# A change to a kernel

A Trainium2 kernel in Tile. Each change is traced through the code before it is run; then its result is given, and at the end why.

## The reference

~~~python
import jax, jax.numpy as jnp
from jax import lax
import numpy as np
D_MODEL = 1024
BATCH = 1
SEQ = 512
DEPTH = 2
N_MIXERS = 2
GLA_HEADS = 4
GLA_KEY_DIM = D_MODEL // 2
GLA_VAL_DIM = D_MODEL
GLA_HEAD_K = GLA_KEY_DIM // GLA_HEADS
GLA_HEAD_V = GLA_VAL_DIM // GLA_HEADS
GLA_GATE_RANK = 16
GLA_GATE_TAU = 16.0
GLA_CHUNK = 64
GLA_IN_DIM = 2 * GLA_KEY_DIM + 2 * GLA_VAL_DIM + GLA_GATE_RANK
SC_WIDTH = D_MODEL
CONV_WIDTH = 3
D_FF = ((8 * D_MODEL // 3 + 255) // 256) * 256
N_GLA = (DEPTH + 1) // 2
N_SC = DEPTH // 2
RMS_EPS = 1e-6
kernel_name = "hybrid_gla_shortconv_convffn"
def rmsnorm(x, g):
    x32 = x.astype(jnp.float32)
    y = x32 * lax.rsqrt(jnp.mean(x32 * x32, axis=-1, keepdims=True) + RMS_EPS)
    return y.astype(x.dtype) * g
def causal_dwconv(x, w):
    T = x.shape[1]
    K = w.shape[1]
    xp = jnp.pad(x, ((0, 0), (K - 1, 0), (0, 0)))
    y = xp[:, 0:T] * w[:, 0]
    for j in range(1, K):
        y = y + xp[:, j:j + T] * w[:, j]
    return y
def to_chunks(t, n_heads, head_dim):
    B, T, _ = t.shape
    n = T // GLA_CHUNK
    return t.reshape(B, n, GLA_CHUNK, n_heads, head_dim).transpose(0, 3, 1, 2, 4)
def gla_mixer(h, w_in, w_gate_up, b_gate, head_norm_g, w_out):
    B, T, _ = h.shape
    proj = h @ w_in
    s1 = GLA_KEY_DIM
    s2 = 2 * GLA_KEY_DIM
    s3 = s2 + GLA_VAL_DIM
    s4 = s3 + GLA_VAL_DIM
    q, k, v, g, a_low = proj[..., :s1], proj[..., s1:s2], proj[..., s2:s3], proj[..., s3:s4], proj[..., s4:]
    log_a = jax.nn.log_sigmoid((a_low @ w_gate_up + b_gate).astype(jnp.float32)) / GLA_GATE_TAU
    qc = to_chunks(q.astype(jnp.float32) * (GLA_HEAD_K ** -0.5), GLA_HEADS, GLA_HEAD_K)
    kc = to_chunks(k.astype(jnp.float32), GLA_HEADS, GLA_HEAD_K)
    vc = to_chunks(v.astype(jnp.float32), GLA_HEADS, GLA_HEAD_V)
    lc = to_chunks(log_a, GLA_HEADS, GLA_HEAD_K)
    bcum = jnp.cumsum(lc, axis=3)
    b_last = bcum[..., -1, :]
    q_in = qc * jnp.exp(bcum)
    k_in = kc * jnp.exp(-bcum)
    mask = jnp.tril(jnp.ones((GLA_CHUNK, GLA_CHUNK), dtype=bool))
    scores = jnp.where(mask, jnp.einsum('bhncd,bhnsd->bhncs', q_in, k_in), 0.0)
    o_intra = jnp.einsum('bhncs,bhnse->bhnce', scores, vc)
    k_dec = kc * jnp.exp(b_last[..., None, :] - bcum)
    chunk_kv = jnp.einsum('bhncd,bhnce->bhnde', k_dec, vc)
    def step(S, inp):
        q_n, kv_n, dec_n = inp
        o_n = jnp.einsum('bhcd,bhde->bhce', q_n, S)
        S = dec_n[..., None] * S + kv_n
        return S, o_n
    S0 = jnp.zeros((B, GLA_HEADS, GLA_HEAD_K, GLA_HEAD_V), jnp.float32)
    xs = (q_in.transpose(2, 0, 1, 3, 4), chunk_kv.transpose(2, 0, 1, 3, 4), jnp.exp(b_last).transpose(2, 0, 1, 3))
    _, o_inter = lax.scan(step, S0, xs)
    o = o_intra + o_inter.transpose(1, 2, 0, 3, 4)
    o = o.transpose(0, 2, 3, 1, 4).reshape(B, T, GLA_HEADS, GLA_HEAD_V)
    o = o * lax.rsqrt(jnp.mean(o * o, axis=-1, keepdims=True) + RMS_EPS)
    o = o.astype(h.dtype) * head_norm_g
    o = o.reshape(B, T, GLA_VAL_DIM) * jax.nn.silu(g)
    return o @ w_out
def short_conv_mixer(h, w_in, conv_w, w_out):
    proj = h @ w_in
    b, c, u = proj[..., :SC_WIDTH], proj[..., SC_WIDTH:2 * SC_WIDTH], proj[..., 2 * SC_WIDTH:]
    y = b * causal_dwconv(c * u, conv_w)
    return y @ w_out
def conv_ffn(h, w_up, conv_w, w_down):
    up = causal_dwconv(h @ w_up, conv_w)
    a, u = up[..., :D_FF], up[..., D_FF:]
    return (jax.nn.silu(a) * u) @ w_down
def setup_inputs(seed: int = 0) -> dict:
    key = jax.random.key(seed)
    ks = jax.random.split(key, 16)
    f32 = jnp.float32
    out_scale = (2.0 * DEPTH) ** -0.5
    nrm = lambda k, shape, s: jax.random.normal(k, shape, f32) * s
    return {
        "x": nrm(ks[0], (BATCH, SEQ, D_MODEL), 1.0),
        "norm_mix_g": 1.0 + nrm(ks[1], (DEPTH, D_MODEL), 0.02),
        "norm_ffn_g": 1.0 + nrm(ks[2], (DEPTH, D_MODEL), 0.02),
        "gla_w_in": nrm(ks[3], (N_GLA, D_MODEL, GLA_IN_DIM), D_MODEL ** -0.5),
        "gla_w_gate_up": nrm(ks[4], (N_GLA, GLA_GATE_RANK, GLA_KEY_DIM), GLA_GATE_RANK ** -0.5),
        "gla_b_gate": nrm(ks[5], (N_GLA, GLA_KEY_DIM), 0.1),
        "gla_head_norm_g": 1.0 + nrm(ks[6], (N_GLA, GLA_HEADS, GLA_HEAD_V), 0.02),
        "gla_w_out": nrm(ks[7], (N_GLA, GLA_VAL_DIM, D_MODEL), GLA_VAL_DIM ** -0.5 * out_scale),
        "sc_w_in": nrm(ks[8], (N_SC, D_MODEL, 3 * SC_WIDTH), D_MODEL ** -0.5),
        "sc_conv_w": nrm(ks[9], (N_SC, SC_WIDTH, CONV_WIDTH), CONV_WIDTH ** -0.5),
        "sc_w_out": nrm(ks[10], (N_SC, SC_WIDTH, D_MODEL), SC_WIDTH ** -0.5 * out_scale),
        "ffn_w_up": nrm(ks[11], (DEPTH, D_MODEL, 2 * D_FF), D_MODEL ** -0.5),
        "ffn_conv_w": nrm(ks[12], (DEPTH, 2 * D_FF, CONV_WIDTH), CONV_WIDTH ** -0.5),
        "ffn_w_down": nrm(ks[13], (DEPTH, D_FF, D_MODEL), D_FF ** -0.5 * out_scale),
        "final_norm_g": 1.0 + nrm(ks[14], (D_MODEL,), 0.02),
    }
def reference(x, norm_mix_g, norm_ffn_g, gla_w_in, gla_w_gate_up, gla_b_gate, gla_head_norm_g, gla_w_out,
              sc_w_in, sc_conv_w, sc_w_out, ffn_w_up, ffn_conv_w, ffn_w_down, final_norm_g):
    for i in range(DEPTH):
        h = rmsnorm(x, norm_mix_g[i])
        j = i // N_MIXERS
        if i % N_MIXERS == 0:
            x = x + gla_mixer(h, gla_w_in[j], gla_w_gate_up[j], gla_b_gate[j], gla_head_norm_g[j], gla_w_out[j])
        else:
            x = x + short_conv_mixer(h, sc_w_in[j], sc_conv_w[j], sc_w_out[j])
        h = rmsnorm(x, norm_ffn_g[i])
        x = x + conv_ffn(h, ffn_w_up[i], ffn_conv_w[i], ffn_w_down[i])
    return rmsnorm(x, final_norm_g)
_drawn_inputs = setup_inputs
def setup_inputs(seed=0):
    import zlib
    import numpy as np
    out = dict(_drawn_inputs(seed))
    spreads = {}
    factors = {'norm_ffn_g': 4.559, 'gla_b_gate': 3.547, 'gla_head_norm_g': 7.6, 'final_norm_g': 2.878}
    for name, (base, spread) in spreads.items():
        noise = np.random.default_rng([zlib.crc32(name.encode()), seed]).standard_normal(out[name].shape)
        drawn = base * np.exp(spread * noise) if base else spread * noise
        out[name] = __import__('jax').numpy.asarray(drawn.astype(out[name].dtype))
    for name, factor in factors.items():
        out[name] = (out[name] * factor).astype(out[name].dtype)
    return out
~~~

## The kernel

This version passes the check below. Lines that stand in the diff are not repeated here, as marked.

~~~python
from contextlib import ExitStack
import numpy as np
import concourse.bass as bass
import concourse.tile as tile
from concourse import mybir
from concourse._compat import with_exitstack
from concourse.masks import make_identity
F32 = mybir.dt.float32
F32R = mybir.dt.float32r
AF = mybir.ActivationFunctionType
ALU = mybir.AluOpType
P = 128
T = 512
D = 1024
KD = D // P
DFF = 2816
NFF = DFF // P
NH = 4
DV = 256
CH = 64
NPAIR = T // P
EPS = 1e-6
UNIT = 1024
DOWN_CUTS = ((0, 8), (8, 16), (16, 22))
@with_exitstack
def trunk_kernel(ctx, tc, xT, w_qk, w_v, w_g, w_al, w_up_gate, b_gate, w_go, w_sc, w_so, w_up, w_dn,
                 vecs, sc_cw, ff_cw, out):
    nc = tc.nc
    V, S, G, PE = nc.vector, nc.scalar, nc.gpsimd, nc.tensor
    const = ctx.enter_context(tc.tile_pool(name="const", bufs=1))
    wraw = ctx.enter_context(tc.tile_pool(name="wraw", bufs=4))
    wsp = ctx.enter_context(tc.tile_pool(name="wsp", bufs=3))
    work = ctx.enter_context(tc.tile_pool(name="work", bufs=2))
    big = ctx.enter_context(tc.tile_pool(name="big", bufs=1))
# ... lines 35 to 110 stand in the diff
        for i, (a, b) in enumerate(terms):
            a, b = (b, a) if w_moving else (a, b)
            PE.matmul(out, lhsT=a, rhs=b, start=first and i == 0, stop=last and i == 2)
    def group(name, xs, nunits=1):
# ... lines 115 to 394 stand in the diff
    a = {k: np.asarray(v) for k, v in inputs.items()}
    lay = np.ascontiguousarray
    def cols(w):
        k, n = w.shape[0] // P, w.shape[1] // P
        return lay(w.reshape(k, P, n, P).transpose(2, 1, 0, 3).reshape(n, P, k * P))
    def per_channel(g):
        return g.reshape(-1, P).T
    wi = a["gla_w_in"][0]
    wv = wi[:, 1024:2048].reshape(4, 2, P, 2, T).transpose(3, 0, 2, 1, 4).reshape(8, P, 1024)
    sc = cols(a["sc_w_in"][0]).reshape(3, KD, P, UNIT).transpose(1, 0, 2, 3).reshape(3 * KD, P, UNIT)
    up = np.stack([cols(w).reshape(2, NFF, P, UNIT).transpose(1, 0, 2, 3).reshape(2 * NFF, P, UNIT)
                   for w in a["ffn_w_up"]])
    vecs = np.concatenate([per_channel(g) for g in (
        a["norm_mix_g"][0], a["norm_ffn_g"][0], a["norm_mix_g"][1], a["norm_ffn_g"][1],
        a["final_norm_g"], a["gla_head_norm_g"][0].reshape(-1))], axis=1)
    ins = {
        "xT": lay(a["x"][0].T).reshape(KD, P, T),
        "w_qk": cols(wi[:, :1024]),
        "w_v": lay(wv),
        "w_g": cols(wi[:, 2048:3072]),
        "w_al": lay(wi[:, 3072:].reshape(KD, P, 16).transpose(1, 0, 2)),
        "w_up_gate": lay(a["gla_w_gate_up"][0]),
        "b_gate": lay(a["gla_b_gate"]),
        "w_go": cols(a["gla_w_out"][0]),
        "w_sc": lay(sc),
        "w_so": cols(a["sc_w_out"][0]),
        "w_up": lay(up),
        "w_dn": np.stack([cols(w) for w in a["ffn_w_down"]]),
        "vecs": lay(vecs),
        "sc_cw": lay(a["sc_conv_w"][0].reshape(KD, P, 3).transpose(1, 0, 2)),
        "ff_cw": lay(a["ffn_conv_w"].reshape(2, 2 * NFF, P, 3).transpose(2, 0, 1, 3)),
    }
    nc = _bacc.Bacc("TRN2", target_bir_lowering=False, num_devices=1)
    arrays, args = {}, []
    for name, arr in ins.items():
        arrays[f"in_{name}"] = arr
        args.append(nc.dram_tensor(f"in_{name}", arr.shape, mybir.dt.from_np(arr.dtype), kind="ExternalInput").ap())
    args.append(nc.dram_tensor("out_0", (KD, P, T), F32, kind="ExternalOutput").ap())
    with tile.TileContext(nc) as tc:
        trunk_kernel(tc, *args)
    r = _run(nc, [arrays], core_ids=[0])
    o = r.results[0]["out_0"]
    return lay(o.reshape(D, T).T).reshape(1, T, D)
~~~

## The check

Each version is built for the chip and then run in the instruction-level simulator with its race detector on. The run must end, and the outputs must be finite and agree with the reference within bounds. A version can fail by a data race, a semaphore race, a deadlock, NaN or inf, wrong values, a read of memory that it has not written, or a refusal by the build. The simulator fills memory that was never written with NaN and refuses most reads of bytes that still belong to an earlier tile. Tile gives a tile its slot at its first write; tiles of one tag take their slots in the order in which the code first writes them, while other ready work may be reordered; a deadlock over slots is found when the kernel is built.

## Change 1, to the kernel above

~~~diff
--- before.py
+++ after.py
@@ -35,76 +35,115 @@
     psp = ctx.enter_context(tc.tile_pool(name="psp", bufs=8, space=bass.MemoryType.PSUM))
     def ps(name):
         return psp.tile([P, T], F32, tag="ps", name=name)
-    def wk(name, shape=(P, T), dt=F32, bufs=2):
-        return work.tile(list(shape), dt, tag=name, name=name, bufs=bufs)
+    def wk(name, shape=(P, T), dt=F32, bufs=2, tag=None):
+        return work.tile(list(shape), dt, tag=tag or name, name=name, bufs=bufs)
     def bt(tag, name, shape=(P, T), dt=F32):
         return big.tile(list(shape), dt, tag=tag, name=name)
-    x = []
-    for k in range(KD):
-        xk = const.tile([P, T], F32, name=f"x{k}")
-        nc.sync.dma_start(xk, xT[k])
-        x.append(xk)
-    vec = const.tile([P, 6 * KD], F32, name="vec")
-    nc.scalar.dma_start(vec, vecs)
-    col = lambda i, k: vec[:, i * KD + k:i * KD + k + 1]
-    alw = const.tile([P, KD, 16], F32, name="alw")
-    nc.scalar.dma_start(alw, w_al)
-    wup = bt("b20h", "wup", (33, T))
-    G.memset(wup, 0.0)
-    nc.scalar.dma_start(wup[0:16, :], w_up_gate)
-    nc.scalar.dma_start(wup[32:33, :], b_gate)
-    sccw = const.tile([P, KD, 3], F32, name="sccw")
-    nc.scalar.dma_start(sccw, sc_cw)
-    ffcw = const.tile([P, 2, 2 * NFF, 3], F32, name="ffcw")
-    nc.scalar.dma_start(ffcw, ff_cw)
-    ident = const.tile([P, P], F32, name="ident")
-    make_identity(nc, ident)
+    epst = const.tile([P, 1], F32, name="epst")
+    G.memset(epst, EPS)
     ones = const.tile([P, P], F32, name="ones")
     G.memset(ones, 1.0)
-    causal = const.tile([P, P], F32, name="causal")
-    G.affine_select(out=causal, in_=ones, compare_op=ALU.is_ge, fill=0.0, base=0,
-                    pattern=[[1, P]], channel_multiplier=-1)
-    tri = const.tile([P, P], F32, name="tri")
-    G.memset(tri, 1.0 / 16.0)
-    G.affine_select(out=tri, in_=tri, compare_op=ALU.is_ge, fill=0.0, base=0,
-                    pattern=[[1, P]], channel_multiplier=-1)
-    G.memset(tri[0:CH, CH:P], 0.0)
-    epst = const.tile([P, 1], F32, name="epst")
-    G.memset(epst, EPS)
+    warm = bt("b21h", "warm", (P, T), F32R)
+    G.memset(warm.bitcast(F32), 0.0)
+    sink = ps("warm")
+    for _ in range(8):
+        PE.matmul(sink, lhsT=warm[:, 0:P], rhs=warm, start=True, stop=True)
+    warm_act = const.tile([P, 1], F32, name="warm_act")
+    S.activation(warm_act, epst, AF.Sqrt)
     class Weights:
-        def __init__(self, units):
-            self.units, self.raw, self.split, self.nl, self.ns = units, {}, {}, 0, 0
+        def __init__(self):
+            self.units, self.raw, self.split, self.hold = [], {}, {}, {}
+            self.nl = self.ns = self.ng = 0
         def load(self):
             if self.nl < len(self.units):
                 src = self.units[self.nl]
                 r = wraw.tile([P, UNIT], F32, tag="wraw", name=f"wr{self.nl}")
                 n = src.shape[1]
-                nc.sync.dma_start(r[:, :n], src)
+                step = UNIT // 2 if self.nl < 2 else UNIT
+                for c in range(0, n, step):
+                    nc.sync.dma_start(r[:, c:min(c + step, n)], src[:, c:min(c + step, n)])
                 self.raw[self.nl] = r[:, :n]
                 self.nl += 1
         def part(self):
             if self.ns < len(self.units):
+                tiles = self.hold.pop(self.ns, lambda: None)()
                 r = self.raw.pop(self.ns)
                 n = r.shape[1]
-                h = wsp.tile([P, UNIT], F32R, tag="wh", name=f"wh{self.ns}")
-                l = wsp.tile([P, UNIT], F32R, tag="wl", name=f"wl{self.ns}")
-                S.copy(h[:, :n], r)
-                V.tensor_sub(l[:, :n], r, h[:, :n].bitcast(F32))
-                self.split[self.ns] = (h[:, :n], l[:, :n])
+                whole = 8 <= self.ns < 16
+                step = UNIT // 2 if self.ns < 2 or tiles else UNIT
+                if not tiles:
+                    h = wsp.tile([P, UNIT], F32R, tag="wh", name=f"wh{self.ns}")
+                    l = wsp.tile([P, UNIT], F32R, tag="wl", name=f"wl{self.ns}")
+                blocks = []
+                for i, c in enumerate(range(0, n, step)):
+                    e = min(c + step, n)
+                    hh, ll = tiles[i] if tiles else (h[:, c:e], l[:, c:e])
+                    hh, ll = hh[:, :e - c], ll[:, :e - c]
+                    S.copy(hh, r[:, c:e])
+                    V.tensor_sub(ll, r[:, c:e], hh.bitcast(F32))
+                    blocks += [(hh[:, b:b + P], ll[:, b:b + P]) for b in range(0, e - c, P)]
+                self.split[self.ns] = (h, l) if whole else blocks
                 self.ns += 1
-        def get(self, i):
+        def take(self):
             self.load()
             self.part()
-            return self.split.pop(i)
-    units = [w_qk[i] for i in range(8)] + [w_v[i] for i in range(8)] + [w_g[i] for i in range(8)]
-    units += [w_go[i] for i in range(8)]
+            self.ng += 1
+            return self.split.pop(self.ng - 1)
+    W = Weights()
+    W.units += [w_qk[i] for i in range(8)] + [w_v[i] for i in range(8)] + [w_g[i] for i in range(8)]
+    W.units += [w_go[i] for i in range(8)]
     def ff_units(l):
         u = [w_up[l, j] for j in range(2 * NFF)]
         return u + [w_dn[l, m][:, a * P:b * P] for m in range(KD) for a, b in DOWN_CUTS]
-    units += ff_units(0) + [w_sc[i] for i in range(3 * KD)] + [w_so[i] for i in range(KD)] + ff_units(1)
-    W = Weights(units)
-    nextu = iter(range(len(units)))
-    take = lambda: W.get(next(nextu))
+    W.units += ff_units(0) + [w_sc[i] for i in range(3 * KD)] + [w_so[i] for i in range(KD)] + ff_units(1)
+    take = W.take
+    vec = const.tile([P, 6 * KD], F32, name="vec")
+    nc.scalar.dma_start(vec, vecs)
+    col = lambda i, k: vec[:, i * KD + k:i * KD + k + 1]
+    x = [const.tile([P, T], F32, name=f"x{k}") for k in range(KD)]
+    alw = const.tile([P, KD, 16], F32, name="alw")
+    nc.sync.dma_start(x[0], xT[0])
+    W.load()
+    nc.sync.dma_start(x[1], xT[1])
+    W.load()
+    nc.sync.dma_start(x[2], xT[2])
+    nc.scalar.dma_start(alw, w_al)
+    for k in range(3, KD):
+        nc.sync.dma_start(x[k], xT[k])
+    W.load()
+    W.load()
+    zraw = bt("b6l", "zraw")
+    G.memset(zraw, 0.0)
+    for g in range(4):
+        nc.scalar.dma_start(zraw[32 * g + 1:32 * g + 17, :], w_up_gate)
+    for g in range(2):
+        nc.scalar.dma_start(zraw[32 * g:32 * g + 1, :], b_gate)
+    sccw = const.tile([P, KD, 3], F32, name="sccw")
+    nc.scalar.dma_start(sccw, sc_cw)
+    ffcw = const.tile([P, 2, 2 * NFF, 3], F32, name="ffcw")
+    nc.scalar.dma_start(ffcw, ff_cw)
+    als = [bt(f"b5{hl}", f"als{hl}", (P, 4, P), F32R) for hl in "hl"]
+    for t in als:
+        G.memset(t.bitcast(F32), 0.0)
+    ident = const.tile([P, P], F32, name="ident")
+    make_identity(nc, ident)
+    onesr = const.tile([P, P], F32R, name="onesr")
+    V.tensor_copy(onesr, ones)
+    causal = const.tile([P, P], F32, name="causal")
+    G.affine_select(out=causal, in_=ones, compare_op=ALU.is_ge, fill=0.0, base=0,
+                    pattern=[[1, P]], channel_multiplier=-1)
+    mid = const.tile([P, P + 1], F32, name="mid")
+    G.memset(mid, 0.0)
+    G.memset(mid[0:CH, 0:CH], -1.0 / 16.0)
+    G.affine_select(out=mid[0:CH, 0:CH], in_=mid[0:CH, 0:CH], compare_op=ALU.is_gt, fill=0.0, base=0,
+                    pattern=[[-1, CH]], channel_multiplier=1)
+    G.memset(mid[CH:P, CH:P], 1.0 / 16.0)
+    G.affine_select(out=mid[CH:P, CH:P], in_=mid[CH:P, CH:P], compare_op=ALU.is_ge, fill=0.0, base=0,
+                    pattern=[[1, CH]], channel_multiplier=-1)
+    G.memset(mid[0:CH, P:P + 1], 1.0 / 16.0)
+    sms = [bt(f"b20{i}", f"sm{i}", (P, NPAIR, P)) for i in "hl"]
+    for t in sms:
+        G.memset(t, 0.0)
     def mm3(out, wparts, xparts, first, last, w_moving=False):
         (wh, wl), (xh, xl) = wparts, xparts
         terms = ((wh, xh), (wh, xl), (wl, xh)) if not w_moving else ((wh, xh), (wl, xh), (wh, xl))
@@ -115,280 +154,376 @@
         out = ps(name)
         k = 0
         for _ in range(nunits):
-            h, l = take()
-            for b in range(h.shape[1] // P):
-                c = slice(b * P, (b + 1) * P)
-                mm3(out, (h[:, c], l[:, c]), xs[k], k == 0, k == len(xs) - 1)
+            for w in take():
+                mm3(out, w, xs[k], k == 0, k == len(xs) - 1)
                 k += 1
         assert k == len(xs)
         return out
-    def split_to(src, hname, lname, pool_tag):
-        h = big.tile([P, T], F32R, tag=f"{pool_tag}h", name=hname)
-        l = big.tile([P, T], F32R, tag=f"{pool_tag}l", name=lname)
+    def split_to(src, name, tag):
+        h = bt(f"{tag}h", f"{name}h", (P, T), F32R)
+        l = bt(f"{tag}l", f"{name}l", (P, T), F32R)
         S.copy(h, src)
         V.tensor_sub(l, src, h.bitcast(F32))
         return h, l
     xparts = [None] * KD
     acc = [None]
-    def norm_in(k, gi):
+    def norm_parts(k, gi):
+        h = bt(f"x{k}h", f"xh{k}", (P, T), F32R)
+        l = bt(f"x{k}l", f"xl{k}", (P, T), F32R)
+        S.activation(h, x[k], AF.Copy, scale=col(gi, k))
+        V.scalar_tensor_tensor(l, x[k], col(gi, k), h.bitcast(F32), op0=ALU.mult, op1=ALU.subtract)
+        xparts[k] = (h, l)
+    def norm_squares(k):
         if k == 0:
             acc[0] = wk("acc", bufs=1)
-        if gi is not None:
-            h = big.tile([P, T], F32R, tag=f"x{k}h", name=f"xh{k}")
-            l = big.tile([P, T], F32R, tag=f"x{k}l", name=f"xl{k}")
-            S.activation(h, x[k], AF.Copy, scale=col(gi, k))
-            V.scalar_tensor_tensor(l, x[k], col(gi, k), h.bitcast(F32), op0=ALU.mult, op1=ALU.subtract)
-            xparts[k] = (h, l)
-        if k == 0:
             S.activation(acc[0], x[k], AF.Square)
         else:
             sq = wk("sq")
             S.activation(sq, x[k], AF.Square)
             V.tensor_add(acc[0], acc[0], sq)
-    def bcast_rows(rt, n):
-        dg = wk("sq", (P, n, P))
-        V.tensor_tensor(dg, ident.unsqueeze(1).to_broadcast([P, n, P]),
-                        rt.unsqueeze(2).to_broadcast([P, n, P]), ALU.mult)
+    def inv_rms(ss, n, cnt, name):
+        rt = wk(name, (P, n))
+        S.activation(rt, ss, AF.Sqrt, bias=epst, scale=1.0 / cnt)
+        V.reciprocal(rt, rt)
+        return rt
+    def token_sums(sq, n=NPAIR):
+        pt = ps("sums")
+        for t in range(n):
+            PE.matmul(pt[:, t:t + 1], lhsT=sq[:, t * P:(t + 1) * P], rhs=ones[:, 0:1], start=True, stop=True)
+        return pt[:, 0:n]
+    def diag_parts(rt):
+        rh = wk("rh", (P, NPAIR), F32R)
+        V.tensor_copy(rh, rt)
+        rl = wk("rl", (P, NPAIR))
+        V.tensor_sub(rl, rt, rh.bitcast(F32))
+        dg = []
+        for part in (rh.bitcast(F32), rl):
+            d = wk("dg", (P, NPAIR, P), F32R, tag="sq")
+            V.tensor_tensor(d, ident.unsqueeze(1).to_broadcast([P, NPAIR, P]),
+                            part.unsqueeze(2).to_broadcast([P, NPAIR, P]), ALU.mult)
+            dg.append(d)
+        return dg
+    def bcast_rows(dg):
         o = ps("rbc")
-        PE.matmul(o, lhsT=ones, rhs=dg.rearrange("p a b -> p (a b)"), start=True, stop=True)
+        for i, d in enumerate(dg):
+            PE.matmul(o, lhsT=onesr, rhs=d.rearrange("p a b -> p (a b)"), start=i == 0, stop=i == 1)
         return o
-    def inv_rms(ss, n, cnt, name):
-        sd = wk(name + "sd", (P, n))
-        S.activation(sd, ss, AF.Sqrt, bias=epst, scale=1.0 / cnt)
-        rt = wk(name + "rt", (P, n))
-        V.reciprocal(rt, sd)
-        return rt
-    def norm_scale():
-        pt = ps("ssq")
-        for t in range(NPAIR):
-            PE.matmul(pt[:, t:t + 1], lhsT=acc[0][:, t * P:(t + 1) * P], rhs=ones[:, 0:1],
-                      start=True, stop=True)
-        rt = inv_rms(pt[:, 0:NPAIR], NPAIR, D, "n")
-        o = bcast_rows(rt, NPAIR)
+    def norm_stats():
+        rt = inv_rms(token_sums(acc[0]), NPAIR, D, "rt")
+        return rt, diag_parts(rt)
+    def norm_rows(dg):
         r = wk("r", bufs=1)
-        S.copy(r, o)
-        return r, rt
+        S.copy(r, bcast_rows(dg))
+        return r
     def conv3(u, cw, name):
         c = wk(name)
         S.activation(c, u, AF.Copy, scale=cw[:, 2:3])
         V.scalar_tensor_tensor(c[:, 1:], u[:, :T - 1], cw[:, 1:2], c[:, 1:], op0=ALU.mult, op1=ALU.add)
         V.scalar_tensor_tensor(c[:, 2:], u[:, :T - 2], cw[:, 0:1], c[:, 2:], op0=ALU.mult, op1=ALU.add)
         return c
-    for _ in range(4):
-        W.load()
-    alh = wsp.tile([P, KD, P], F32R, tag="wh", name="alh")
-    all_ = wsp.tile([P, KD, P], F32R, tag="wl", name="all_")
-    G.memset(alh.bitcast(F32), 0.0)
-    G.memset(all_.bitcast(F32), 0.0)
-    S.copy(alh[:, :, 0:16], alw)
-    V.tensor_sub(all_[:, :, 0:16], alw, alh[:, :, 0:16].bitcast(F32))
-    for k in range(KD):
-        norm_in(k, 0)
-        if k in (2, 4):
-            W.part()
+    norm_parts(0, 0)
+    W.part()
+    norm_parts(1, 0)
+    W.part()
+    for i, t in enumerate(als):
+        ks = slice(4 * i, 4 * i + 4)
+        S.copy(t[:, :, 1:17], alw[:, ks])
+        V.tensor_sub(t[:, :, 97:113], alw[:, ks], t[:, :, 1:17].bitcast(F32))
+        for c in (33, 65):
+            V.tensor_copy(t[:, :, c:c + 16], t[:, :, 1:17].bitcast(F32))
+    for k in range(2, KD):
+        norm_parts(k, 0)
+    wq = [take(), take()]
+    q_ps = [ps("q0"), ps("q1")]
     al_ps = ps("al")
     for k in range(KD):
-        mm3(al_ps, (alh[:, k], all_[:, k]), xparts[k], k == 0, k == KD - 1)
-    q_ps = [group(f"q{h}", xparts) for h in range(2)]
-    r, rt = norm_scale()
-    al = bt("b20l", "al", (33, T))
-    G.memset(al, 1.0)
-    V.tensor_mul(al[0:32, :], al_ps[0:32, :], r[0:32, :])
+        for h in range(2):
+            mm3(q_ps[h], wq[h][k], xparts[k], k == 0, k == KD - 1)
+        for i in range(2):
+            PE.matmul(al_ps, lhsT=als[k // 4][:, k % 4], rhs=xparts[k][i], start=k == 0 and i == 0,
+                      stop=k == KD - 1 and i == 1)
+    for k in range(KD):
+        norm_squares(k)
+    q_ps.append(group("q2", xparts))
+    rt, dg = norm_stats()
+    q_ps.append(group("q3", xparts))
+    r = norm_rows(dg)
+    qs, ks = [], []
+    def key_head(h):
+        kp = group(f"k{h}", xparts)
+        kt = bt(f"b{18 + h // 2}{'hl'[h % 2]}", f"ks{h}")
+        V.tensor_mul(kt, kp, r)
+        ks.append(kt)
+    al = bt("b6h", "al")
+    V.tensor_mul(al, al_ps, r)
+    alr = bt("b21h", "alr", (P, T), F32R)
+    S.copy(alr, al)
+    V.tensor_sub(alr[64:96], al[64:96], alr[64:96].bitcast(F32))
+    for g in range(2):
+        G.memset(alr[32 * g:32 * g + 1].bitcast(F32), 1.0)
+    zw = bt("b21l", "zw", (P, T), F32R)
+    S.copy(zw, zraw)
+    V.tensor_sub(zw[32:64], zraw[32:64], zw[32:64].bitcast(F32))
+    for h in range(NH):
+        qt = bt(f"b{16 + h // 2}{'hl'[h % 2]}", f"qs{h}")
+        V.scalar_tensor_tensor(qt, q_ps[h], float(P) ** -0.5, r, op0=ALU.mult, op1=ALU.mult)
+        qs.append(qt)
+    key_head(0)
     lsig = []
     for t in range(NPAIR):
         z = ps("z")
-        PE.matmul(z, lhsT=al[:, t * P:(t + 1) * P], rhs=wup, start=True, stop=True)
-        za = wk("u", bufs=3)
+        PE.matmul(z, lhsT=alr[:, t * P:(t + 1) * P], rhs=zw, start=True, stop=True)
         ls = bt(f"b{t // 2}{'hl'[t % 2]}", f"lsig{t}")
         V.tensor_single_scalar(ls, z, 0.0, op=ALU.min)
+        za = wk("u", bufs=3)
         V.scalar_tensor_tensor(za, ls, 2.0, z, op0=ALU.mult, op1=ALU.subtract)
         S.activation(za, za, AF.Exp)
         S.activation(za, za, AF.Ln, bias=1.0)
         V.tensor_sub(ls, ls, za)
         lsig.append(ls)
-    q_ps += [group(f"q{h}", xparts) for h in range(2, NH)]
-    qs, ks = [], []
-    for h in range(NH):
-        qt = bt(f"b{2 + h // 2}{'hl'[h % 2]}", f"qs{h}")
-        V.scalar_tensor_tensor(qt, q_ps[h], float(P) ** -0.5, r, op0=ALU.mult, op1=ALU.mult)
-        qs.append(qt)
-    for h in range(NH):
-        kp = group(f"k{h}", xparts)
-        kt = bt(f"b{4 + h // 2}{'hl'[h % 2]}", f"ks{h}")
-        V.tensor_mul(kt, kp, r)
-        ks.append(kt)
+    for h in range(1, NH):
+        key_head(h)
+    wst = [None] * NH
+    def decays(h):
+        w = wk("wst", (P, NPAIR, 2), bufs=4)
+        wst[h] = wk("wsum", (P, NPAIR), bufs=4)
+        for i in range(2):
+            bc = ps("bc")
+            for b in range(2):
+                PE.matmul(bc[:, b * (P + 1):(b + 1) * (P + 1)], lhsT=lsig[2 * i + b][:, h * P:(h + 1) * P],
+                          rhs=mid, start=True, stop=True)
+            b3 = bc[:, 0:2 * (P + 1)].rearrange("p (a b) -> p a b", b=P + 1)
+            V.tensor_copy(w[:, 2 * i:2 * i + 2, :], b3[:, :, P - 1:P + 1])
+            for src, sign in ((qs[h], 1.0), (ks[h], -1.0)):
+                e = wk("e", (P, 2, P), tag="c0" if sign > 0 else "c1")
+                S.activation(e, b3[:, :, 0:P], AF.Exp, scale=sign)
+                s = src[:, 2 * i * P:2 * (i + 1) * P]
+                V.tensor_mul(s, s, e.rearrange("p a b -> p (a b)"))
+        V.tensor_add(wst[h][:, 0:3], w[:, 0:3, 0], w[:, 1:4, 1])
+        S.activation(wst[h][:, 0:3], wst[h][:, 0:3], AF.Exp)
     v = [[bt(f"b{8 + t}{n}", f"v{t}{n}") for n in "hl"] for t in range(NPAIR)]
-    for n in range(2):
-        vps = [ps(f"v{n}_{t}") for t in range(NPAIR)]
-        for u in range(4):
-            h, l = take()
-            for b in range(2):
-                k = 2 * u + b
-                c = slice(b * T, (b + 1) * T)
-                for t in range(NPAIR):
-                    ts = slice(t * P, (t + 1) * P)
-                    xh, xl = xparts[k]
-                    mm3(vps[t], (h[:, c], l[:, c]), (xh[:, ts], xl[:, ts]), k == 0, k == KD - 1, w_moving=True)
-        for t in range(NPAIR):
-            S.activation(v[t][n], vps[t], AF.Copy, scale=rt[:, t:t + 1])
-    yo = []
+    vps = [None] * NPAIR
+    def v_unit(n, u):
+        if u == 0:
+            vps[:] = [ps(f"v{n}_{t}") for t in range(NPAIR)]
+        wh, wl = take()
+        for b in range(2):
+            k = 2 * u + b
+            c = slice(b * T, (b + 1) * T)
+            for t in range(NPAIR):
+                xh, xl = xparts[k]
+                ts = slice(t * P, (t + 1) * P)
+                mm3(vps[t], (wh[:, c], wl[:, c]), (xh[:, ts], xl[:, ts]), k == 0, k == KD - 1, w_moving=True)
+        if u == 3:
+            for t in range(NPAIR):
+                S.activation(v[t][n], vps[t], AF.Copy, scale=rt[:, t:t + 1])
+    kdt, st, sm = [None] * NH, [None] * NH, [None] * NH
+    yo, hss = [None] * 2 * NH, [None] * NH
+    def head_scores(h):
+        sp = ps("sc")
+        kt_ps = ps("kt")
+        for p in range(NPAIR):
+            c = slice(p * P, (p + 1) * P)
+            PE.matmul(sp[:, c], lhsT=ks[h][:, c], rhs=qs[h][:, c], start=True, stop=True)
+        for p in range(NPAIR - 1):
+            c = slice(p * P, (p + 1) * P)
+            PE.transpose(kt_ps[:, c], ks[h][:, c], ident)
+        sm[h] = sms[h % 2]
+        V.copy_predicated(sm[h], causal.bitcast(mybir.dt.uint32).unsqueeze(1).to_broadcast([P, NPAIR, P]),
+                          sp.rearrange("p (a b) -> p a b", b=P))
+        kdt[h] = bt(f"b2{'hl'[h % 2]}", f"kdt{h}", (P, 3 * P))
+        S.copy(kdt[h], kt_ps[:, :3 * P])
+    def head_states(h):
+        hl = "hl"[h % 2]
+        a, b = bt(f"b3{hl}", f"sta{h}", (P, 2, DV)), bt(f"b4{hl}", f"stb{h}", (P, DV))
+        st[h] = [a[:, 0], a[:, 1], b]
+        kva, kvb = ps("kva"), ps("kvb")
+        for p, kv in enumerate((kva[:, 0:DV], kva[:, DV:2 * DV], kvb[:, 0:DV])):
+            PE.matmul(kv, lhsT=kdt[h][:, p * P:(p + 1) * P],
+                      rhs=v[p][h // 2][:, (h % 2) * DV:(h % 2 + 1) * DV], start=True, stop=True)
+            if p:
+                V.tensor_add(st[h][p], st[h][p - 1], kv)
+            S.activation(st[h][p], st[h][p] if p else kv, AF.Copy, scale=wst[h][:, p:p + 1])
+    sqs = [None] * NH
+    def head_out(h):
+        sqs[h] = bt(f"b7{'hl'[h % 2]}", f"sqs{h}")
+        for e in range(2):
+            op = ps("o")
+            for p in range(NPAIR):
+                c = slice(p * P, (p + 1) * P)
+                ve = v[p][h // 2][:, (h % 2) * DV + e * P:(h % 2) * DV + (e + 1) * P]
+                PE.matmul(op[:, c], lhsT=ve, rhs=sm[h][:, p], start=True, stop=p == 0)
+                if p:
+                    PE.matmul(op[:, c], lhsT=st[h][p - 1][:, e * P:(e + 1) * P], rhs=qs[h][:, c],
+                              start=False, stop=True)
+            i = 2 * h + e
+            yo[i] = bt(f"b{12 + h}{'hl'[e]}", f"o{i}")
+            S.activation(yo[i], op, AF.Copy, scale=col(5, i))
+            if e == 0:
+                S.activation(sqs[h], op, AF.Square)
+            else:
+                sq = wk("sq")
+                S.activation(sq, op, AF.Square)
+                V.tensor_add(sqs[h], sqs[h], sq)
+    ssm = const.tile([P, NH, NPAIR], F32, name="ssm")
+    def head_sums(h):
+        V.tensor_copy(ssm[:, h, :], token_sums(sqs[h]))
     def gate_tile(i):
         gp = group(f"g{i}", xparts)
         gt = wk("u", bufs=3)
         V.tensor_mul(gt, gp, r)
         S.activation(gt, gt, AF.Silu)
         V.tensor_mul(yo[i], yo[i], gt)
-    sms = [bt(f"b6{i}", f"sm{i}", (P, NPAIR, P)) for i in "hl"]
-    for t in sms:
-        G.memset(t, 0.0)
-    ssm = const.tile([P, NH, NPAIR], F32, name="ssm")
-    for h in range(NH):
-        hl = "hl"[h % 2]
-        bc = ps("bc")
-        for t in range(NPAIR):
-            PE.matmul(bc[:, t * P:(t + 1) * P], lhsT=lsig[t][:, h * P:(h + 1) * P], rhs=tri,
-                      start=True, stop=True)
-        bc3 = bc.rearrange("p (c s) -> p c s", s=CH)
-        bl = wk("bl", (P, 2 * NPAIR))
-        V.tensor_copy(bl, bc3[:, :, CH - 1])
-        ebl = wk("ebl", (P, NPAIR, 2))
-        S.activation(ebl.rearrange("p a b -> p (a b)"), bl, AF.Exp)
-        dec = wk("dec", (P, NPAIR))
-        V.tensor_mul(dec, ebl[:, :, 0], ebl[:, :, 1])
-        eq = wk("c0")
-        S.activation(eq, bc, AF.Exp)
-        ek = wk("c0")
-        S.activation(ek, bc, AF.Exp, scale=-1.0)
-        db = wk("c1", (P, 2 * NPAIR, CH))
-        V.tensor_tensor(db, bc3, bl.unsqueeze(2).to_broadcast([P, 2 * NPAIR, CH]), ALU.subtract)
-        S.activation(db, db, AF.Exp, scale=-1.0)
-        qi = wk("c1", (P, NPAIR, 2, CH))
-        V.tensor_mul(qi.rearrange("p a b s -> p (a b s)"), qs[h], eq)
-        qp = bt(f"b12{hl}", f"qp{h}", (P, NPAIR, 2, CH))
-        G.tensor_copy(qp[:, :, 0, :], qi[:, :, 0, :])
-        V.tensor_tensor(qp[:, :, 1, :], qi[:, :, 1, :],
-                        ebl[:, :, 0:1].to_broadcast([P, NPAIR, CH]), ALU.mult)
-        kk = wk("kk", (P, 2 * NPAIR, 2, CH), bufs=1)
-        k3 = ks[h].rearrange("p (c s) -> p c s", s=CH)
-        V.tensor_mul(kk[:, :, 0, :], k3, ek.rearrange("p (c s) -> p c s", s=CH))
-        V.tensor_mul(kk[:, :, 1, :], k3, db)
-        kk5 = kk.rearrange("p (a b) i s -> p a b i s", b=2)
-        kd = bt(f"b13{hl}", f"kd{h}", (P, NPAIR, 2, CH))
-        V.tensor_tensor(kd[:, :, 0, :], kk5[:, :, 0, 1, :],
-                        ebl[:, :, 1:2].to_broadcast([P, NPAIR, CH]), ALU.mult)
-        G.tensor_copy(kd[:, :, 1, :], kk5[:, :, 1, 1, :])
-        kkf = kk.rearrange("p c i s -> p (c i s)")
-        sp = ps("sc")
-        for p in range(NPAIR):
-            for b in range(2):
-                PE.matmul(sp[:, (2 * p + b) * CH:(2 * p + b + 1) * CH],
-                          lhsT=kkf[:, p * 2 * P + b * CH:p * 2 * P + b * CH + P], rhs=qi[:, p, b, :],
-                          start=True, stop=True)
-        sm = sms[h % 2]
-        V.copy_predicated(sm, causal.bitcast(mybir.dt.uint32).unsqueeze(1).to_broadcast([P, NPAIR, P]),
-                          sp.rearrange("p (a b) -> p a b", b=P))
-        kt_ps = ps("kt")
-        for p in range(NPAIR - 1):
-            PE.transpose(kt_ps[:, p * P:(p + 1) * P], kd[:, p].rearrange("p b s -> p (b s)"), ident)
-        kdt = bt(f"b14{hl}", f"kdt{h}", (P, 3 * P))
-        S.copy(kdt, kt_ps[:, :3 * P])
-        st = [bt(f"b15{hl}", f"sta{h}", (P, 2, DV)), bt(f"b21{hl}", f"stb{h}", (P, DV))]
-        st = [st[0][:, 0], st[0][:, 1], st[1]]
-        for p in range(NPAIR - 1):
-            kv = ps("kv")
-            PE.matmul(kv[:, :DV], lhsT=kdt[:, p * P:(p + 1) * P], rhs=v[p][h // 2][:, (h % 2) * DV:(h % 2 + 1) * DV],
-                      start=True, stop=True)
-            if p == 0:
-                V.tensor_copy(st[0], kv[:, :DV])
-            else:
-                V.scalar_tensor_tensor(st[p], st[p - 1], dec[:, p:p + 1], kv[:, :DV], op0=ALU.mult, op1=ALU.add)
-        sqs = bt(f"b7{hl}", f"sqs{h}")
-        for e in range(2):
-            op = ps("o")
-            for p in range(NPAIR):
-                c = slice(p * P, (p + 1) * P)
-                ve = v[p][h // 2][:, (h % 2) * DV + e * P:(h % 2) * DV + (e + 1) * P]
-                PE.matmul(op[:, c], lhsT=ve, rhs=sm[:, p], start=True, stop=p == 0)
-                if p:
-                    PE.matmul(op[:, c], lhsT=st[p - 1][:, e * P:(e + 1) * P],
-                              rhs=qp[:, p].rearrange("p b s -> p (b s)"), start=False, stop=True)
-            ot = bt(f"b{16 + h}{'hl'[e]}", f"o{2 * h + e}")
-            S.activation(ot, op, AF.Copy, scale=col(5, 2 * h + e))
-            yo.append(ot)
-            if e == 0:
-                S.activation(sqs, op, AF.Square)
-            else:
-                sq = wk("sq")
-                S.activation(sq, op, AF.Square)
-                V.tensor_add(sqs, sqs, sq)
-        hp = ps("hss")
-        for t in range(NPAIR):
-            PE.matmul(hp[:, t:t + 1], lhsT=sqs[:, t * P:(t + 1) * P], rhs=ones[:, 0:1],
-                      start=True, stop=True)
-        V.tensor_copy(ssm[:, h, :], hp[:, 0:NPAIR])
-        gate_tile(2 * h)
-        gate_tile(2 * h + 1)
-    hr = inv_rms(ssm.rearrange("p a b -> p (a b)"), NH * NPAIR, DV, "h")
-    yparts = []
-    for h in range(NH):
-        rp = bcast_rows(hr[:, h * NPAIR:(h + 1) * NPAIR], NPAIR)
-        for e in range(2):
-            i = 2 * h + e
+    yparts = [None] * KD
+    def head_norm(hs):
+        n = len(hs) * NPAIR
+        hr = inv_rms(ssm[:, hs[0]:hs[-1] + 1, :].rearrange("p a b -> p (a b)"), n, DV, f"hr{hs[0]}")
+        return {h: diag_parts(hr[:, i * NPAIR:(i + 1) * NPAIR]) for i, h in enumerate(hs)}
+    def head_y(h, dg):
+        rp = bcast_rows(dg)
+        for i in (2 * h, 2 * h + 1):
             t = wk("u", bufs=3)
             V.tensor_mul(t, yo[i], rp)
-            yparts.append(split_to(t, f"yh{i}", f"yl{i}", f"b{i}"))
+            yparts[i] = split_to(t, f"y{i}", f"b{i}")
+    decays(0)
+    decays(1)
+    for u in range(4):
+        v_unit(0, u)
+    head_scores(0)
+    v_unit(1, 0)
+    head_states(0)
+    decays(2)
+    v_unit(1, 1)
+    head_out(0)
+    head_scores(1)
+    decays(3)
+    v_unit(1, 2)
+    head_sums(0)
+    head_states(1)
+    v_unit(1, 3)
+    head_out(1)
+    head_scores(2)
+    gate_tile(0)
+    head_sums(1)
+    head_states(2)
+    gate_tile(1)
+    head_out(2)
+    head_scores(3)
+    gate_tile(2)
+    head_sums(2)
+    head_states(3)
+    gate_tile(3)
+    head_out(3)
+    dgs = head_norm((0,))
+    gate_tile(4)
+    head_sums(3)
+    head_y(0, dgs[0])
+    dgs = head_norm((1,))
+    gate_tile(5)
+    head_y(1, dgs[1])
+    dgs = head_norm((2,))
+    gate_tile(6)
+    head_y(2, dgs[2])
+    dgs = head_norm((3,))
+    gate_tile(7)
+    head_y(3, dgs[3])
     def residual(src, gi):
         for m in range(KD):
-            op = src(m)
-            V.tensor_add(x[m], x[m], op)
-            norm_in(m, gi)
+            V.tensor_add(x[m], x[m], src(m))
+            norm_parts(m, gi)
+            norm_squares(m)
     residual(lambda m: group(f"go{m}", yparts), 1)
-    def ffn(l, gnext):
-        gp, sc = [], {}
-        def post(j, ups):
+    def ffn_up(l):
+        gp, r = [], None
+        for j in range(NFF):
+            ups = [group("up0", xparts)]
+            if j == 0:
+                _, dg = norm_stats()
+            ups.append(group("up1", xparts))
+            if j == 0:
+                r = norm_rows(dg)
             cs = []
             for i in range(2):
                 u = wk("u", bufs=3)
-                V.tensor_mul(u, ups[i], sc["r"])
+                V.tensor_mul(u, ups[i], r)
                 cs.append(conv3(u, ffcw[:, l, i * NFF + j, :], f"c{i}"))
             S.activation(cs[0], cs[0], AF.Silu)
             V.tensor_mul(cs[1], cs[1], cs[0])
-            gp.append(split_to(cs[1], f"gh{j}", f"gl{j}", f"b{j}"))
-        pend = []
-        for j in range(NFF):
-            ups = []
-            for i in range(2):
-                ups.append(group(f"up{i}", xparts))
-                if j == 0 and i == 0:
-                    sc["r"], _ = norm_scale()
-            post(j, ups)
-        residual(lambda m: group(f"dn{m}", gp, nunits=3), gnext)
-    ffn(0, 2)
+            gp.append(split_to(cs[1], f"g{j}", f"b{j}"))
+        return gp
+    gp = ffn_up(0)
+    residual(lambda m: group(f"dn{m}", gp, nunits=3), 2)
     yparts = []
-    rr = None
     for i in range(KD):
-        bp = group("scb", xparts)
+        cp = group("scc", xparts)
         if i == 0:
-            rr, _ = norm_scale()
-        cp = group("scc", xparts)
+            _, dg = norm_stats()
         up = group("scu", xparts)
+        if i == 0:
+            r = norm_rows(dg)
         cr = wk("u", bufs=3)
-        V.tensor_mul(cr, cp, rr)
+        V.tensor_mul(cr, cp, r)
         ur = wk("u", bufs=3)
-        V.tensor_mul(ur, up, rr)
+        V.tensor_mul(ur, up, r)
         V.tensor_mul(ur, ur, cr)
         cv = conv3(ur, sccw[:, i, :], "c0")
-        br = wk("c1")
-        V.tensor_mul(br, bp, rr)
-        V.tensor_mul(cv, cv, br)
-        yparts.append(split_to(cv, f"sh{i}", f"sl{i}", f"b{i}"))
+        V.tensor_mul(cv, cv, r)
+        bp = group("scb", xparts)
+        V.tensor_mul(cv, cv, bp)
+        yparts.append(split_to(cv, f"s{i}", f"b{i}"))
     residual(lambda m: group(f"so{m}", yparts), 3)
-    ffn(1, None)
-    rf, _ = norm_scale()
-    for k in range(KD):
-        o = wk("u", bufs=3)
-        V.scalar_tensor_tensor(o, x[k], col(4, k), rf, op0=ALU.mult, op1=ALU.mult)
-        nc.sync.dma_start(out[k], o)
+    gp = ffn_up(1)
+    for i in range(3):
+        W.hold[len(W.units) - 3 + i] = lambda i=i: [
+            [bt(f"x{2 * i + j}{hl}", f"wlast{i}{j}{hl}", (P, T), F32R) for hl in "hl"] for j in range(2)]
+    for m in range(KD - 1):
+        V.tensor_add(x[m], x[m], group(f"dn{m}", gp, nunits=3))
+        norm_squares(m)
+    wlast = take() + take() + take()
+    HT = T // 2
+    def last_group(op, th, ks):
+        c = slice(th * HT, (th + 1) * HT)
+        for k in ks:
+            gh, gl = gp[k]
+            mm3(op, wlast[k], (gh[:, c], gl[:, c]), k == 0, k == NFF - 1)
+    def last_square(op, th):
+        c = slice(th * HT, (th + 1) * HT)
+        V.tensor_add(x[KD - 1][:, c], x[KD - 1][:, c], op)
+        sq = wk("sq", (P, HT))
+        S.activation(sq, x[KD - 1][:, c], AF.Square)
+        return sq
+    def last_stats(sq, th):
+        pt = ps("sums")
+        for t in range(2):
+            c = slice(th * HT + t * P, th * HT + (t + 1) * P)
+            PE.matmul(pt[:, t:t + 1], lhsT=acc[0][:, c], rhs=ones[:, 0:1], start=True, stop=False)
+            PE.matmul(pt[:, t:t + 1], lhsT=sq[:, t * P:(t + 1) * P], rhs=ones[:, 0:1], start=False, stop=True)
+        return inv_rms(pt[:, 0:2], 2, D, f"rl{th}")
+    def last_rows(rt):
+        rb = ps("rb")
+        for t in range(2):
+            PE.matmul(rb[:, t * P:(t + 1) * P], lhsT=rt[:, t:t + 1].to_broadcast([P, P]), rhs=ident,
+                      start=True, stop=True)
+        return rb[:, 0:HT]
+    def last_out(rb, th):
+        c = slice(th * HT, (th + 1) * HT)
+        for q in range(2):
+            o = wraw.tile([P, 4, HT], F32, tag="wraw", name=f"o{th}{q}")
+            for i in range(4):
+                k = 4 * q + i
+                V.scalar_tensor_tensor(o[:, i], x[k][:, c], col(4, k), rb, op0=ALU.mult, op1=ALU.mult)
+            nc.sync.dma_start(out[4 * q:4 * q + 4, :, c].rearrange("a p t -> p a t"), o)
+    ops = [ps("dn7a")[:, 0:HT], ps("dn7b")[:, 0:HT]]
+    last_group(ops[0], 0, range(NFF))
+    sq = last_square(ops[0], 0)
+    last_group(ops[1], 1, range(0, 7))
+    rl = last_stats(sq, 0)
+    last_group(ops[1], 1, range(7, 14))
+    rb = last_rows(rl)
+    last_group(ops[1], 1, range(14, NFF))
+    last_out(rb, 0)
+    sq = last_square(ops[1], 1)
+    last_out(last_rows(last_stats(sq, 1)), 1)
 def kernel(**inputs):
     import concourse.bacc as _bacc
     from concourse.bass_utils import run_bass_kernel_spmd as _run
~~~

### Trace

1. The hunks in order.
   - Hunk 1, setup: `wk` gains `tag`. A `warm` tile on b21h and a PSUM `sink` appear. `Weights` gains `hold`, `ng` and 512-wide pieces. Loads are reordered. `zraw` (b6l), `als` (b5h/b5l), `onesr` and `mid` [128,129] are new, and `sms` moves here from b6 to b20; `wup` and `tri` go.
   - Hunk 2, helpers: `group` iterates blocks from `take()`. The norm is split into `norm_parts`, `norm_squares`, `norm_stats` and `norm_rows`. `diag_parts` puts two F32R tiles on tag `sq`.
   - Hunk 2, GLA: gate, decay, state and output are rewritten around a mid-pair reference, interleaved with the v and g units.
   - Hunk 2, tail: short conv takes its groups in the order `scc`, `scu`, `scb`. The last `dn` column runs in halves with weights on tags x0 to x5, and output goes through `wraw` tiles.
   - The host code after the hunk is unchanged.

2. Can `wq = [take(), take()]` lock over `wsp` (3 slots)? Two `W.part()` calls fill slots 0 and 1. The first `take()` parts unit 2 into slot 2. The second parts unit 3, which needs unit 0's slot while its readers come later in the code. Those readers are matmuls on `wq[0][k]`. They need units 0 and 1, `xparts` 0 to 7 and `als`, all written earlier, and nothing from unit 3. The `S.copy` of unit 3 waits on PE, and PE waits on nothing behind it. No cycle. `wraw`: load 4 takes the slot of unit 0, already parted.

3. PSUM, 8 slots, up to the keys: warm, q0, q1, al, q2, sums, q3, rbc make eight. k0 is the ninth and takes warm's slot, whose last access is the eighth warm matmul. In the second v pass four banks are held by `vps`; kva, kvb, bc, o, sc, kt and sums share the other four and each is drained by V or S without waiting for v n=1. Heads 0 and 1 read `v[p][0]`; heads 2 and 3 read `v[p][1]`, written in `v_unit(1, 3)` before `head_states(2)`. Slots suffice.

4. Gate path: do the 128 rows add up to the old product? `als` columns 1..16, 33..48 and 65..80 hold the high weights, 97..112 the low. `alr` is the rounded `al`, with `alr[64:96]` replaced by the remainder and rows 0 and 32 set to 1. `zw` holds high parts, with rows 32..63 replaced by low parts. The sum is ah·wh + ah·wl + al·wh + (low-weight product)·wh, plus b high (row 0) and b low (row 32). Rows 64 and 96 of `zraw` stay zero by its memset. Unwritten rows do not exist: `als` and `zraw` are cleared whole. Correct.

5. Decay: columns 0..63 of `mid` give -(sum over s>c)/16, which is B(c) - Bmid. Columns 64..127 give the sum from 64 to c, the same quantity. Column 128 gives the first-half sum. The second select starts at partition 64, and the Trainium skill does not say how its channel index counts there; counted from the slice it is right. `wst[p]` = w[p,0] + w[p+1,1] is the log decay from mid p to mid p+1. `st[p]` = (st[p-1] + kv)·exp(wst[p]), and the output adds q·st[p-1] in the reference of pair p. The product telescopes to exp(B(c) - B(s)). Only columns 0..2 of `wst[h]` are read and all are written.

6. PSUM accumulation: `op` does start and then add for each p before the next p starts. The PSUM page of the Trainium skill says a start clears the written-bits of the whole bank but not its data, so finished column ranges survive. `last_stats` pairs its start and its add per column in the same way. `kva` holds two single matmuls. Sound.

7. Big tags with one slot each: b0/b1 lsig, then y0/y1; the last lsig reader is `decays(3)`. b2 kdt, b3 sta, b4 stb and b7 sqs finish before `head_y(1)` to `head_y(3)` overwrite them. `sms[0]` is rewritten by `head_scores(2)` after `head_out(0)` read it. Two `sq` slots are held by `dg` from each `norm_stats` until its `norm_rows`; no other `sq` tile is written in between. No conflict.

8. Last `dn` column: is `hold` set before the units are parted? After `ffn_up(1)`, 24 takes remain and `ns` stands at total-22, so units total-3 onward are not yet parted. Widths 1024, 1024 and 768 give 8+8+6 = 22 blocks, which is NFF. Tags x0 to x5 were last read by `ffn_up(1)`. `acc` sums k=0..6 and `sq` supplies k=7. The stationary operand in `last_rows` has a zero step; it yields rt[n] on every row. The page on TensorE gives no rule against it for fp32, so legality is not established by a line, although nothing printed refuses it.

9. SBUF: `kk` (4096 B), `tri` (512 B), `bl`, `ebl` and `dec` leave; `onesr` (512 B), `mid` (516 B) and small vectors enter. The total falls.

10. Short conv: which unit does each `take()` deliver? The host line is `cols(a["sc_w_in"][0]).reshape(3, KD, P, UNIT).transpose(1, 0, 2, 3).reshape(3 * KD, P, UNIT)`. The index of length 3 runs over b, c, u, because the reference slices `proj` as b, c, u. After the transpose, w_sc[3i] is b of block i, w_sc[3i+1] is c, w_sc[3i+2] is u. Inside the kernel `W.units += ... [w_sc[i] for i in range(3 * KD)]` keeps that order, and `take` pops `split` by an increasing `ng`. The tile name "scc" plays no part in choosing the unit.

11. Running block 0: the old code took `scb`, `scc`, `scu`, matching b, c, u. The new code calls `cp = group("scc", xparts)` first, so `cp` holds b; `up` then holds c; `bp = group("scb", xparts)` comes last and holds u. The arithmetic is `cr` = b·r, `ur` = c·r·`cr`, `cv` = conv(b·c), then `V.tensor_mul(cv, cv, r)` and times `bp`. The result is u·conv(b·c), where the reference has b·conv(c·u). Blocks 3 and 7 shift alike: units 9, 10, 11 and 21, 22, 23 come in the same order.

12. Could the two agree? With width-3 taps, conv(b·c)(t)·u(t) contains b(t-1)c(t-1)u(t), while the reference contains b(t)c(t-1)u(t-1). Only the tap at lag zero agrees. Does the host order change anywhere? The diff ends at the head of `kernel`, and the printed `sc` line stands. So two of three taps are wrong in every channel of the second mixer, and the error enters `x`, the second FFN and the output.

13. Weighing: no lock, unwritten read or space fault was found. The partition-64 select and the zero-step stationary operand remain mild uncertainties, both of which could only surface as other failures. The unit order is wrong on every schedule and all its values are finite. The version should build and run to the end, and then differ from the reference in its outputs.

Verdict before the run: it gives wrong values (chance of passing: 3 in 100).

### Result

The version gave wrong values.

~~~text
output 0 (1, 512, 1024): relative error 9.281e-02 (under 2e-2 is asked for); farthest at (0, 397, 897): -1.8886003494262695 for -0.46675077080726624
~~~

## Trying a fix

Steps 10 and 11 found this fault. The relative error 9.281e-02 on `output 0`, farthest at (0, 397, 897), is finite and fits roles b, c, u shifted in one mixer. A repair must deliver c, u, b per block; reordering `W.units` keeps the new schedule.

~~~diff
--- before.py
+++ after.py
@@ -96,5 +96,6 @@
         u = [w_up[l, j] for j in range(2 * NFF)]
         return u + [w_dn[l, m][:, a * P:b * P] for m in range(KD) for a, b in DOWN_CUTS]
-    W.units += ff_units(0) + [w_sc[i] for i in range(3 * KD)] + [w_so[i] for i in range(KD)] + ff_units(1)
+    W.units += ff_units(0) + [w_sc[3 * i + j] for i in range(KD) for j in (1, 2, 0)]
+    W.units += [w_so[i] for i in range(KD)] + ff_units(1)
     take = W.take
     vec = const.tile([P, 6 * KD], F32, name="vec")
~~~

Each block now receives c, u and b in the order in which `cp`, `up` and `bp` take them, so the product is b·conv(c·u) with both factors of `r` kept. The list still has 24 short-conv units of equal width, so counts, slots and the `hold` indices stay. The remaining risk is a smaller numerical error elsewhere that this one hid; the traced gate, decay and tail algebra makes that unlikely. Chance of passing: 94 in 100.

The patched version passed the check.

The run confirms that the take order was the fault: with units arriving as c, u, b the check passes (the patched version was not run on a chip). The patch cures the arithmetic, adds no dependency, and gives up no part of the change. The host line for `sc` is another place to mend, instead of this one, not besides it. The forecast's count of 24 short-conv units holds. Its "both factors of `r`" is one short: the product carries three, one on `cp`, one on `up` and one on `cv`. Its "must deliver c, u, b" is too strict: `cp` and `up` enter only as a product, so u, c, b would serve as well, and so would taking `scb` first again as before the change.

## Why change 1 failed

The deciding rule comes from the code: unit order must equal take order, because `take` returns `self.split.pop(self.ng - 1)` and a tile name such as "scc" selects nothing. Before the change the same host layout was safe, because the groups were taken as `scb`, `scc`, `scu`. A chip would compute the same wrong product, since the operands themselves are wrong (not run).

The trace in hindsight. Steps 10 to 12 decided it: the host order b, c, u against the takes `scc`, `scu`, `scb`, and the tap-by-tap comparison.

Step 13 is wrong that both of its uncertainties could only surface as other failures: a select that counted its partitions wrongly would have spoiled `mid` and so could also have given wrong values, the kind of failure that the unit order gave.

The patched version differs from the failing one only in the order of the `w_sc` units, so its pass settles in the simulator the doubts of step 5 (the select that starts at partition 64) and step 8 (the zero-step stationary operand). It settles neither for a chip.

To carry over. When a change reorders calls that draw weights from one sequential stream, list the stream's unit order beside the new take order for one block, ignoring tile names.
